# A change to a kernel

A Trainium2 kernel in raw Bass. Each change is traced through the code before it is run; then its result is given, and at the end why.

## The inputs

From the reference program:

~~~python
D_MODEL = 1024
BATCH = 1
SEQ = 512
DEPTH = 2
N_MIXERS = 2
N_SSD_LAYERS = (DEPTH + 1) // 2
N_DSA_LAYERS = DEPTH // 2
EPS = 1e-6
SSD_EXPAND = 2
SSD_D_INNER = SSD_EXPAND * D_MODEL
SSD_HEAD_DIM = 64
SSD_HEADS = SSD_D_INNER // SSD_HEAD_DIM
SSD_GROUPS = 8
SSD_HEADS_PER_GROUP = SSD_HEADS // SSD_GROUPS
SSD_STATE = 128
SSD_CONV = 4
SSD_CHUNK = 128
SSD_GN = SSD_GROUPS * SSD_STATE
SSD_CONV_DIM = SSD_D_INNER + 2 * SSD_GN
SSD_PROJ = SSD_D_INNER + SSD_CONV_DIM + SSD_HEADS
ATT_HEADS = 16
ATT_KV_HEADS = 4
ATT_Q_PER_KV = ATT_HEADS // ATT_KV_HEADS
ATT_HEAD_DIM = 64
IDX_HEADS = 8
IDX_HEAD_DIM = 64
TOPK_MAX = 256
Q_BLOCK = 128
DSA_Q_END = ATT_HEADS * ATT_HEAD_DIM
DSA_K_END = DSA_Q_END + ATT_KV_HEADS * ATT_HEAD_DIM
DSA_V_END = DSA_K_END + ATT_KV_HEADS * ATT_HEAD_DIM
DSA_QI_END = DSA_V_END + IDX_HEADS * IDX_HEAD_DIM
DSA_KI_END = DSA_QI_END + IDX_HEAD_DIM
DSA_PROJ = DSA_KI_END + IDX_HEADS
MOE_GROUPS = 4
MOE_EXPERTS_PER_GROUP = 4
MOE_TOPK = 2
~~~

The reference program's inputs, by name, type and shape:

~~~text
x: float32 [1, 512, 1024]
c: float32 [1, 1024]
ada_w: float32 [2, 1024, 6144]
ada_b: float32 [2, 6144]
norm_mix: float32 [2, 1024]
norm_ffn: float32 [2, 1024]
ssd_w_in: float32 [1, 1024, 6176]
ssd_conv_w: float32 [1, 4, 4096]
ssd_conv_b: float32 [1, 4096]
ssd_dt_bias: float32 [1, 32]
ssd_a_log: float32 [1, 32]
ssd_d: float32 [1, 32]
ssd_norm: float32 [1, 2048]
ssd_w_out: float32 [1, 2048, 1024]
dsa_w_in: float32 [1, 1024, 2120]
dsa_q_norm: float32 [1, 64]
dsa_k_norm: float32 [1, 64]
dsa_w_out: float32 [1, 1024, 1024]
moe_w_group: float32 [2, 1024, 4]
moe_b_group: float32 [2, 4]
moe_w_expert: float32 [2, 1024, 16]
moe_b_expert: float32 [2, 16]
moe_w1: float32 [2, 16, 1024, 256]
moe_w3: float32 [2, 16, 1024, 256]
moe_w2: float32 [2, 16, 256, 1024]
~~~

## The kernel

This version passes the check below. Parts that the changes do not touch are left out, as marked.

~~~python
from contextlib import ExitStack
import numpy as np
import concourse.bass as bass
from concourse import mybir
F32 = mybir.dt.float32
I32 = mybir.dt.int32
ALU = mybir.AluOpType
ACT = mybir.ActivationFunctionType
AX = mybir.AxisListType
P = 128
D = 1024
SEQ = 512
NT = SEQ // P
KD = D // P
# ... lines 15 to 18 left out
G = 8
HEADS = 32
HD = 64
# ... lines 22 to 34 left out
OFF_QI, OFF_KI, OFF_WI = 1536, 2048, 2112
NG, EG = 4, 4
NE = NG * EG
FH = 256
HALF = P // 2
NP = NE // 2
OVER = 2 * SEQ // (HALF + 1)
NB = NP + OVER
OVER_AT = tuple(range(HALF, SEQ, P))
ADA_SLOT = KD * D
EXPERT_SLOT = KD * 2 * FH + 2 * D
PER_USE = {
    "n_sq": NT, "n_rs": 1, "n_xn": NT, "n_col": 1, "n_tr": KD, "n_ev0": KD // 2, "n_ev1": KD // 2,
# ... lines 48 to 58 stand in the diff
def build(nc, t):
    with ExitStack() as ctx:
        def sb(name, shape, dt=F32):
# ... lines 62 to 74 stand in the diff
            return not isinstance(value, int) or value > 0
        def chunks_before(u):
            tt, kv = u // 4, u % 4
            return 4 * (tt * (tt + 1) // 2) + kv * (tt + 1) + u // 2
        def xo_bank(tt, hh):
# ... lines 80 to 91 stand in the diff
        ident = sb("ident", [P, P])
        upto = sb("upto", [P, P])
        after = sb("after", [P, P])
        before = sb("before", [P, P])
# ... lines 96 to 113 left out
        work = sb("work", [P, 18944])
        class Carve:
            def __init__(self):
                self.at = 0
            def __call__(self, *shape, dt=F32):
# ... lines 119 to 125 left out
                    v = v.rearrange("p (a b) -> p a b", b=shape[1])
                if len(shape) == 3:
# ... lines 128 to 134 stand in the diff
        cv = Carve()
        yT = cv(CT, SEQ)
        zs = [cv(NT, GC) for _ in range(2)]
        upad_at = cv.at
# ... lines 139 to 156 left out
        xbcT = [xn_flat[:, i * 2048:(i + 1) * 2048].rearrange("p (a b) -> p a b", b=SEQ) for i in range(2)]
        mv = Carve()
        xg = [mv(D) for _ in range(2)]
        xgT = [mv(KD, P) for _ in range(2)]
# ... lines 161 to 167 stand in the diff
        lg = mv(NT, NG + NE)
        gsh, cand, goh, ein, oh1, oh2, m4 = (mv(NT, 4) for _ in range(7))
        prod = mv(NT, NE)
        picked = [mv(2, NT, NE) for _ in range(3)]
        M = mv(2, NT, NE)
        MM, rank, toff = (mv(NT, NE) for _ in range(3))
        g1, g2, g3, wc1, wc2, mx1, mx2 = (mv(NT) for _ in range(7))
        tot, over, cumi, base2 = (mv(NE) for _ in range(4))
        past = mv(NT, NE)
# ... lines 177 to 188 stand in the diff
        qT = av(8, SEQ)
        kT = av(KVH, SEQ)
        qiT = av(4, SEQ)
        kiT = av(SEQ)
# ... lines 193 to 204 left out
        nmx, rinv = av(4, 4), av(QH)
        rsum = av(2, QH)
# ... lines 207 to 214 stand in the diff
        late_sum = [zs[1].rearrange("p a b -> p (a b)"), work[:, upad_at:upad_at + D]]
        wq = [ada_buf[:, i * 4096:(i + 1) * 4096].rearrange("p (k f) -> p k f", k=KD) for i in range(2)]
        wkv = wts[:, 0:4096].rearrange("p (k f) -> p k f", k=KD)
        wqi = wts[:, 4096:8192].rearrange("p (k f) -> p k f", k=KD)
# ... lines 219 to 221 left out
        dsa_in = t["dsa_w_in"][0].rearrange("(p k) n -> p k n", k=KD)
# ... lines 223 to 228 left out
        def overflow(eng, l):
            eng.wait_ge(sem(f"over_ids.{l}"), count(f"over_ids.{l}", 1))
# ... lines 231 to 241 stand in the diff
            def load_ada(i, buf, s):
                sp.dma_start(buf, ada_d[i // 6, i % 6]).then_inc(s, 16)
            def load_group(g, par):
                s = sem(f"group_w{par}")
                for dst, col, n in ((0, OFF_X, GC), (GC, OFF_B, NS), (GC + NS, OFF_C, NS), (GC + 2 * NS, OFF_Z, GC)):
                    sp.dma_start(gw[par][:, :, dst:dst + n], w_in[:, :, bass.DynSlice(g * n + col, n)]).then_inc(s, 16)
# ... lines 248 to 264 left out
            def load_expert(l, e, s):
                for i, w in enumerate(("moe_w1", "moe_w3")):
                    src = t[w][l].rearrange("e (p k) f -> e p k f", k=KD)[bass.DynSlice(e, 1)].rearrange("o p k f -> (o p) k f")
                    sp.dma_start(w13[s][:, i], src).then_inc(sem(f"exp13_{s}.{l}"), 16)
            def load_w2(l, e, s):
                src = t["moe_w2"][l].rearrange("e (p k) n -> e p k n", k=2)[bass.DynSlice(e, 1)].rearrange("o p k n -> (o p) k n")
                sp.dma_start(w2s[s], src).then_inc(sem(f"exp2_{s}.{l}"), 16)
            for g in range(G):
                if g == G - 1:
                    sp.wait_ge(sem("pe_z"), NT * G)
                    for n in range(2):
                        load_wo(n)
                    for e in range(2):
                        load_expert(0, e, e)
# ... lines 279 to 286 stand in the diff
            sp.wait_ge(sem("d_late"), 1)
            load_ada(11, ada[0], sem("ada_in"))
            for n in range(3, 8):
                sp.wait_ge(sem("pe_wo"), n - 1)
                load_wo(n)
                if n == 5:
                    sp.wait_ge(sem("d_late"), 2)
# ... lines 294 to 326 stand in the diff
                sp.dma_start(qkw[i * HD:(i + 1) * HD, 1:2], t["dsa_k_norm"].rearrange("o (d a) -> d (o a)", a=1)).then_inc(sem("wqi_in"), 16)
            sp.dma_start(wiw, dsa_in[:, :, OFF_WI:OFF_WI + IH]).then_inc(sem("wqi_in"), 16)
            for i in range(2):
                sp.dma_start(wq[i], dsa_in[:, :, OFF_Q + i * 512:OFF_Q + (i + 1) * 512]).then_inc(sem("wq_in"), 16)
            sp.dma_start(wkv, dsa_in[:, :, OFF_K:OFF_K + 512]).then_inc(sem("wkv_in"), 16)
# ... lines 332 to 344 left out
            for i in range(NT):
                sp.wait_ge(sem("x_up.4"), count("x_up.4", i + 1))
# ... lines 347 to 349 left out
        def _(pool):
# ... lines 351 to 394 left out
            def step(g, j, par, last):
# ... lines 396 to 401 left out
                if j < NT - 1:
                    pool.wait_ge(sem("d_xdt"), m + 1)
                    if due(g * (NT - 1) + j):
                        pool.wait_ge(sem("pe_st"), count("pe_st", g * (NT - 1) + j))
                    pool.tensor_tensor(xd.rearrange("p (h d) -> p h d", d=HD), xdt.rearrange("p (h d) -> p h d", d=HD),
                                       bc(dte[:, j, bass.DynSlice(g * JH, JH)], HD), ALU.mult).then_inc(sem("p_xd"), 1)
                pool.wait_ge(sem("d_y"), count("d_y", m + 1))
                pool.wait_ge(sem("d_zs"), m + 1)
# ... lines 410 to 430 left out
            def moe(l):
                norm(1 + 2 * l)
                pool.wait_ge(sem(f"xn_stored.{l}"), count(f"xn_stored.{l}", 16))
                pool.wait_ge(sem(f"d_idx.{l}"), count(f"d_idx.{l}", 1))
                filling = overflow(pool, l)
                def gather(b):
                    if due(2 * (b - 1)):
                        pool.wait_ge(sem(f"pe_t.{l}"), count(f"pe_t.{l}", 2 * (b - 1)))
                    pool.indirect_dma_start(xg[b % 2], None, xn_dram[l],
# ... lines 440 to 453 stand in the diff
                                                bass.IndirectOffsetOnAxis(ap=sloti[:, c, tt:tt + 1], axis=0)
                                                ).then_inc(sem(f"yg_{tt}.{l}"), 16)
                return filling
            moe(0)
# ... lines 458 to 465 left out
        def _(pe):
            credit(pe, [n for n in CREDIT if n[:2] == "pe"])
            def mm(out, lhsT, rhs, k, n):
                return pe.matmul(out, lhsT, rhs, start=(k == 0), stop=(k == n - 1))
# ... lines 470 to 473 left out
            def norm(i):
                pe.wait_ge(sem(f"n_xn.{i}"), count(f"n_xn.{i}", NT))
                for k in range(KD):
# ... lines 477 to 480 left out
                    last.then_inc(sem(f"n_tr.{i}"), 1)
# ... lines 482 to 484 left out
            def gate(i, banks):
                for k in range(KD):
                    last = pe.matmul(bank[banks[k // 4]][:, (k % 4) * P:(k % 4 + 1) * P],
                                     modcol[:, 3 * i + 2, k:k + 1].broadcast_to([P, P]), ident[:], start=True, stop=True)
                    if k % 4 == 3:
                        last.then_inc(sem(f"pe_gate.{i}"), 1)
            pe.wait_ge(sem("consts"), 1)
            pe.wait_ge(sem("par_in"), 160)
# ... lines 493 to 506 left out
            def project_x(gn, par, j):
                n = gn * NT + j
                if due(n - 1):
                    pe.wait_ge(sem("a_xe"), n - 1)
                for k in range(KD):
                    last = mm(bank[j % 2][:], gw[par][:, k, j * P:(j + 1) * P], hT[:, k, :], k, KD)
                last.then_inc(sem("pe_x"), 1)
            def project_z(gn, par, j):
                n = gn * NT + j
                if due(n):
                    pe.wait_ge(sem("d_zs"), n)
# ... lines 518 to 534 left out
                last.then_inc(sem("pe_xt"), 1)
# ... lines 536 to 538 left out
                          ).then_inc(sem("pe_cb"), 1)
# ... lines 540 to 559 left out
                last.then_inc(sem("pe_y"), 1)
# ... lines 561 to 573 left out
            pe.wait_ge(sem("group_w0"), 64)
# ... lines 575 to 610 left out
            pe.wait_ge(sem("a_ye"), count("a_ye", G * NT))
            pe.wait_ge(sem("d_ad"), count("d_ad", G))
# ... lines 613 to 630 left out
            def moe(l):
# ... lines 632 to 642 left out
                pe.matmul(bank[5][:, 0:NT * NE], before[:], m2, start=True, stop=True)
                pe.matmul(bank[5][:, NT * NE:2 * NT * NE], ones[:], m2, start=True, stop=True).then_inc(sem(f"pe_rank.{l}"), 1)
                pe.wait_ge(sem(f"d_r.{l}"), count(f"d_r.{l}", 1))
# ... lines 646 to 653 stand in the diff
                        for k in range(4):
                            kk_ = hh * 4 + k
                            last = pe.transpose(bank[hh][:, k * P:(k + 1) * P], xg[par][:, kk_:D:KD], ident[:])
                        last.then_inc(sem(f"pe_t.{l}"), 1)
                def rows_ready(b):
                    pe.wait_ge(sem(f"t_ev0.{l}"), count(f"t_ev0.{l}", b + 1))
# ... lines 660 to 681 stand in the diff
                    for k in range(2):
                        last = pe.transpose(bank[4][:, k * P:(k + 1) * P], hid[:, k:FH:2], ident[:])
                    last.then_inc(sem(f"pe_ht.{l}"), 1)
                def hidden_ready(b):
# ... lines 686 to 757 stand in the diff
            for j in range(5):
# ... lines 759 to 769 left out
            def index(tt):
# ... lines 771 to 773 left out
                for h in range(IH):
# ... lines 775 to 777 left out
                    rows = slice((h % 2) * HD, (h % 2 + 1) * HD)
# ... lines 779 to 813 left out
            def scores(u):
                tt, kv = u // 4, u % 4
                w = (tt + 1) * P
                for i in range(4):
                    h = 4 * kv + i
                    rows = slice((h % 2) * HD, (h % 2 + 1) * HD)
# ... lines 820 to 823 left out
            def turn_weights(u):
                tt = u // 4
                base = chunks_before(u)
# ... lines 827 to 856 left out
            def project_out(tt, q):
                hh = q // 2
# ... lines 859 to 884 left out
        def _(act):
# ... lines 886 to 891 left out
                        act.wait_ge(sem("x_up"), (i - 1) * NT + tt + 1)
# ... lines 893 to 900 left out
            s = sem("par_in")
# ... lines 902 to 911 left out
            act.wait_ge(sem("c_in"), 16)
# ... lines 913 to 919 left out
            def conv_in(gn, par, j):
# ... lines 921 to 923 left out
                act.wait_ge(sem("pe_x"), n + 1)
# ... lines 925 to 927 left out
                act.activation(cacc[j % 2], bank[j % 2][:], ACT.Identity, bias=gp[par][:, j, 4:5],
                               scale=gp[par][:, j, 3:4]).then_inc(sem("a_xe"), 1)
            def conv_tanh(gn, j):
                n = gn * NT + j
                act.wait_ge(sem("d_cv"), n + 1)
                act.activation(th[j % 2], cacc[j % 2], ACT.Tanh).then_inc(sem("a_th"), 1)
            def z_tanh(gn, j):
                n = gn * NT + j
                act.wait_ge(sem("pe_z"), n + 1)
                if due(n):
                    act.wait_ge(sem("d_zs"), n)
                act.activation(zt, bank[2][:, 0:GC], ACT.Tanh, scale=0.5).then_inc(sem("a_zt"), 1)
# ... lines 940 to 986 left out
            def moe(l):
                i = 1 + 2 * l
                squares(i)
                act.wait_ge(sem(f"x_up.{i}"), count(f"x_up.{i}", NT))
                s = sem(f"rt_in.{l}")
                act.dma_start(rtw[:, :, 0:NG], t["moe_w_group"][l].rearrange("(p k) n -> p k n", k=KD)).then_inc(s, 16)
# ... lines 993 to 999 stand in the diff
                act.wait_ge(sem(f"d_g.{l}"), count(f"d_g.{l}", 1))
# ... lines 1001 to 1007 stand in the diff
                    for k in range(4):
# ... lines 1009 to 1015 stand in the diff
                    act.activation(mth, bank[2 + par][:, 0:FH], ACT.Tanh, scale=0.5).then_inc(sem(f"a_mt.{l}"), 1)
                def hidden_turned(b):
                    act.wait_ge(sem(f"pe_ht.{l}"), count(f"pe_ht.{l}", b + 1))
# ... lines 1019 to 1071 stand in the diff
                copy(qiT[:, j, :] if j < 4 else kiT, bank[j % 2][:]).then_inc(sem("a_qi"), 1)
            def rectify(tt):
# ... lines 1074 to 1112 left out
            def turned_weights(u):
                base = chunks_before(u)
                if due(u // 2):
                    act.wait_ge(sem("pe_pv"), u // 2)
                for c in range(u // 4 + 1):
                    act.wait_ge(sem("pe_pt"), base + c + 1)
                    copy(PT[u % 2][:, c, :], bank[4 + (base + c) % 2][:]).then_inc(sem("a_pt"), 1)
# ... lines 1120 to 1135 left out
        def _(dve):
# ... lines 1137 to 1176 left out
            def gate(i, banks, dst):
                for hh in range(2):
                    dve.wait_ge(sem(f"pe_gate.{i}"), count(f"pe_gate.{i}", hh + 1))
                    dve.tensor_copy(dst.rearrange("p (q k) -> p k q", k=KD)[:, 4 * hh:4 * hh + 4, :],
                                    bank[banks[hh]][:].rearrange("p (k q) -> p k q", k=4)).then_inc(sem(f"d_gate.{i}"), 1)
# ... lines 1182 to 1187 left out
                dve.wait_ge(sem("par_in"), 160)
# ... lines 1189 to 1231 left out
                dve.wait_ge(sem("a_xe"), n + 1)
# ... lines 1233 to 1236 left out
                ins.then_inc(sem("d_cv"), 1)
            def conv_silu(gn, par, j):
                n = gn * NT + j
                dve.wait_ge(sem("a_th"), n + 1)
# ... lines 1241 to 1243 left out
                dve.wait_ge(sem("a_zt"), n + 1)
                stt(zs[par][:, j], zt, 1.0, bank[2][:, 0:GC], ALU.add, ALU.mult).then_inc(sem("d_zs"), 1)
# ... lines 1246 to 1255 left out
                    dve.wait_ge(sem("pe_xt"), m + 1)
                    dve.tensor_tensor(heads(xdt), heads(bank[3][:, 0:GC]), bc(dt[:, j, hs], HD), ALU.mult).then_inc(sem("d_xdt"), 1)
# ... lines 1258 to 1264 left out
                    dve.wait_ge(sem("pe_cb"), m + 1)
# ... lines 1266 to 1269 left out
                    dve.wait_ge(sem("pe_y"), m + 1)
# ... lines 1271 to 1311 left out
            for tt in range(NT):
                dve.wait_ge(sem("pe_wo"), CT // 2 - 2 + tt + 1)
                for hh in range(2):
                    half = slice(hh * 512, (hh + 1) * 512)
# ... lines 1316 to 1324 left out
            def moe(l):
# ... lines 1326 to 1392 left out
                dve.tensor_copy(idx, bank[6][:, 0:NB]).then_inc(sem(f"d_idx.{l}"), 1)
# ... lines 1394 to 1403 left out
                dve.reciprocal(g1, g1)
# ... lines 1405 to 1411 stand in the diff
                    for k in range(4):
# ... lines 1413 to 1477 stand in the diff
            dve.drain()
# ... lines 1479 to 1541 left out
            def output(tt, hh):
                half = slice(hh * 512, (hh + 1) * 512)
                dve.wait_ge(sem("pe_xo"), 2 * tt + hh + 1)
                dve.tensor_tensor(xo[hh], xo_bank(tt, hh)[:], gatebc1[:, half], ALU.mult).then_inc(sem("d_xo"), 1)
                dve.drain()
                ins = dve.tensor_tensor(x[:, tt, half], x[:, tt, half], xo[hh], ALU.add)
                if hh == 1:
                    ins.then_inc(sem("x_up.3"), 1)
# ... lines 1550 to 1567 left out
def kernel(**inputs):
# ... lines 1569 to 1578 left out
    result = run_bass_kernel_spmd(nc, [arrays], core_ids=[0])
    return result.results[0]["out"]
~~~

## The check

Each version is built for the chip and then run in the instruction-level simulator with its race detector on. The run must end, and the outputs must be finite and agree with the reference within bounds. A version can fail by a data race, a semaphore race, a deadlock, NaN or inf, wrong values, a read of memory that it has not written, or a refusal by the build. The simulator fills memory that was never written with NaN and refuses most reads of bytes that still belong to an earlier tile.

## Change 1, to the kernel above

~~~diff
--- before.py
+++ after.py
@@ -48,11 +48,17 @@
     "pe_gate": 2, "d_gate": 2, "x_up": NT,
     "xn_stored": 16, "rt_in": 64, "pe_rt": 1, "d_g": 1, "d_e": 1, "a_r": 2, "d_m": 1, "pe_rank": 1, "d_r": 1,
     "pe_idx": 1, "d_idx": 1, "over_ids": 1,
-    **{f"exp13_{s}": 32 * (NP // 2 + (OVER + 3 - s) // 4) for s in range(4)},
-    **{f"exp2_{s}": 16 * (NP // 2 + (OVER + 3 - s) // 4) for s in range(4)},
-    "y_stored_0": 16 * ((NB + 1) // 2), "y_stored_1": 16 * (NB // 2),
-    "pe_t": 2 * NB, "t_ev0": NB, "t_ev1": NB, "pe_h": NB, "a_mt": NB, "d_hid": NB, "pe_ht": NB, "a_ht": NB, "pe_o": NB,
-    "d_yo": NB, "yg_0": 32, "yg_1": 32, "yg_2": 32, "yg_3": 32,
+    "yg_0": 32, "yg_1": 32, "yg_2": 32, "yg_3": 32,
+}
+BY_LAYER = ("pe_t", "t_ev0", "t_ev1", "pe_h", "a_mt", "d_hid", "pe_ht", "a_ht", "pe_o", "d_yo",
+            *(f"y_stored_{i}" for i in range(2)), *(f"exp13_{s}" for s in range(6)), *(f"exp2_{s}" for s in range(6)))
+SECOND_LIFE = {
+    **{f"exp13_{s}.1": (f"ada_first0{s}", 16) for s in range(4)}, "exp13_4.1": ("ada_first10", 16), "exp13_5.1": ("ada_first11", 16),
+    "exp2_0.1": ("group_w0", 16 * G * 2), "exp2_1.1": ("group_w1", 16 * G * 2), "exp2_2.1": ("wo_in0", 64), "exp2_3.1": ("wo_in1", 64),
+    "exp2_4.1": ("ada_first12", 16), "exp2_5.1": ("ada_first13", 16), "y_stored_0.1": ("c_in", 16), "y_stored_1.1": ("par_in", 160),
+    "pe_t.1": ("pe_x", G * NT), "t_ev0.1": ("d_cv", G * NT), "t_ev1.1": ("a_xe", G * NT), "pe_h.1": ("pe_y", G * NT),
+    "a_mt.1": ("a_th", G * NT), "d_hid.1": ("d_zs", G * NT), "pe_ht.1": ("pe_xt", G * NT), "a_ht.1": ("a_zt", G * NT),
+    "pe_o.1": ("pe_cb", G * NT), "d_yo.1": ("d_xdt", G * NT),
 }
 CREDIT = ("pe_df", "pe_st", "pe_yt", "d_bt", "a_ex", "a_yn", "a_ye", "d_skip", "d_cb", "d_w", "d_y", "d_st", "d_mu",
           "d_ad", "p_y")
@@ -62,13 +68,17 @@
             return ctx.enter_context(nc.sbuf_tensor(name, shape, dt))
         sems = {}
         def sem(name):
-            name = name.split(".")[0]
+            if name.split(".")[0] not in BY_LAYER:
+                name = name.split(".")[0]
+            name = SECOND_LIFE.get(name, (name, 0))[0]
             if name not in sems:
-                sems[name] = ctx.enter_context(nc.semaphore(name))
+                sems[name] = ctx.enter_context(nc.semaphore(name.replace(".", "_l")))
             return sems[name]
         def count(name, value):
             base, _, use = name.partition(".")
-            if use:
+            if use and base in BY_LAYER:
+                value = value + SECOND_LIFE.get(name, (name, 0))[1]
+            elif use:
                 value = value + (int(use) - (base == "x_up")) * PER_USE[base]
             return value + (base in CREDIT)
         def due(value):
@@ -80,12 +90,19 @@
             return bank[6] if tt == NT - 1 and hh == 1 else bank[7]
         def xo_freed(tt, hh):
             return 2 * tt if tt == NT - 1 else 2 * tt + hh
+        def over_slot(ob):
+            return (2 * (NP % 3) + ob) % 6
+        def over_freed(ob):
+            return NP - 3 + ob // 2 + 1 if ob < 6 else NP + ob - 6 + 1
+        def over_use(ob):
+            s = over_slot(ob)
+            return sum(1 for p in range(NP) if p % 3 == s // 2) + sum(1 for o in range(ob) if over_slot(o) == s)
         def credit(eng, names):
             for name in names:
                 eng.sem_inc(sem(name), 1)
         bank = [ctx.enter_context(nc.psum_tensor(f"bank{i}", [P, 512], F32)) for i in range(8)]
         xn_dram = [nc.dram_tensor(f"xn_rows{l}", (SEQ, D), F32, kind="Internal").ap() for l in range(2)]
-        y_dram = nc.dram_tensor("slot_rows", ((NB + 1) * P, D), F32, kind="Internal").ap()
+        y_dram = nc.dram_tensor("slot_rows", (NB * P, D), F32, kind="Internal").ap()
         x = sb("x_res", [P, NT, D])
         xn = sb("xn", [P, NT, D])
         wts = sb("wts", [P, 4 * EXPERT_SLOT])
@@ -128,7 +145,7 @@
                     v = v.rearrange("p (a b c) -> p a b c", b=shape[1], c=shape[2])
                 return v
         xn_flat = xn[:].rearrange("p t d -> p (t d)")
-        slot = [wts[:, i * EXPERT_SLOT:(i + 1) * EXPERT_SLOT] for i in range(4)]
+        slot = [wts[:, i * EXPERT_SLOT:(i + 1) * EXPERT_SLOT] for i in range(4)] + [work[:, 18944 - EXPERT_SLOT:]]
         ada_buf = wts[:, 2 * EXPERT_SLOT:2 * EXPERT_SLOT + ADA_SLOT]
         hT_flat = wts[:, 2 * EXPERT_SLOT + ADA_SLOT:]
         hT = hT_flat.rearrange("p (k t) -> p k t", k=KD)
@@ -161,7 +178,8 @@
         mth, mh1, hid = mv(FH), mv(FH), mv(FH)
         hidT = mv(2, P)
         yo = [mv(D) for _ in range(2)]
-        yg = [[mv(D) for _ in range(2)] for _ in range(2)] + [xg, [v.rearrange("p k t -> p (k t)") for v in xgT]]
+        yg = [[slot[4][:, (2 * i + c) * D:(2 * i + c + 1) * D] for c in range(2)] for i in range(2)] + [
+            xg, [v.rearrange("p k t -> p (k t)") for v in xgT]]
         gatebc = mv(D)
         rtw = mv(KD, NG + NE)
         rtb = mv(NG + NE)
@@ -177,12 +195,14 @@
         first, slf, rowf, blk = (mv(2, NT) for _ in range(4))
         sloti = mv(2, NT, dt=I32)
         rowi = mv(2, NT, dt=I32)
-        R = mv(8, P)
+        R = xg[0].rearrange("p (n r) -> p n r", n=8)
         Bm = mv(8, NB)
         idx = mv(NB, dt=I32)
         ovt = mv(OVER, NE)
         ovf = mv(OVER)
         ovi = mv(OVER + 1, dt=I32)
+        low_w2 = work[:, 18944 - EXPERT_SLOT - 2 * D:18944 - EXPERT_SLOT]
+        assert mv.at <= 18944 - EXPERT_SLOT - 2 * D, mv.at
         av = Carve()
         qkn = av(QH * HD + 2 * KVH * HD)
         V = av(NT, KVH * HD)
@@ -207,8 +227,12 @@
         gatebc1 = av(D)
         Sm = [xn_flat[:, i * 2048:(i + 1) * 2048].rearrange("p (a b) -> p a b", b=SEQ) for i in range(2)]
         sqs = xn_flat[:, 0:QK_HEADS * HD]
-        w13 = [s[:, 0:KD * 2 * FH].rearrange("p (w k f) -> p w k f", w=2, k=KD) for s in slot]
-        w2s = [s[:, KD * 2 * FH:].rearrange("p (k n) -> p k n", k=2) for s in slot]
+        up_parts = [s[:, 0:KD * 2 * FH] for s in slot]
+        down_parts = [s[:, KD * 2 * FH:] for s in slot]
+        up_parts.insert(4, xn_flat)
+        down_parts.insert(4, low_w2)
+        w13 = [s.rearrange("p (w k f) -> p w k f", w=2, k=KD) for s in up_parts]
+        w2s = [s.rearrange("p (k n) -> p k n", k=2) for s in down_parts]
         gw = [s.rearrange("p (k f) -> p k f", k=KD) for s in slot[0:2]]
         wo_ssd = [hT_flat[:, i * 2048:(i + 1) * 2048].rearrange("p (c n) -> p c n", c=2) for i in range(2)]
         ada = [ada_buf.rearrange("p (k n) -> p k n", k=KD), yT.rearrange("p c t -> p (c t)").rearrange("p (k n) -> p k n", k=KD)]
@@ -231,11 +255,6 @@
             return eng.value_load(ovi[0:1, OVER:OVER + 1], min_val=0, max_val=OVER)
         def filled(eng, filling, ob):
             return eng.If(ob < filling)
-        def top_up(eng, filling, per_block):
-            for ob in range(OVER):
-                with eng.If(filling < ob + 1):
-                    for name, n in per_block:
-                        eng.sem_inc(sem(name.format(par=ob % 2, slot=ob % 4)), n)
         block = ctx.enter_context(nc.Block())
         @block.sync
         def _(sp):
@@ -279,8 +298,8 @@
                         load_w2(0, e, e)
                 ssd_loads(g, g % 2, g >= G - 2)
                 if g == 0:
-                    for n in range(0, (OVER + 1) * P, SEQ):
-                        rows = min(SEQ, (OVER + 1) * P - n)
+                    for n in range(0, OVER * P, SEQ):
+                        rows = min(SEQ, OVER * P - n)
                         sp.dma_start(y_dram[NP * P + n:NP * P + n + rows, :], t["x"][0, 0:rows, :]).then_inc(sem("rows_set"), 16)
             sp.wait_ge(sem("pe_wo"), 1)
             load_wo(2)
@@ -294,33 +313,35 @@
                     load_expert(0, 2, 2)
                     load_w2(0, 2, 2)
             def moe_loads(l):
+                sp.wait_ge(sem(f"x_up.{1 + 2 * l}"), count(f"x_up.{1 + 2 * l}", NT))
+                load_expert(l, 5, 5)
+                load_w2(l, 5, 5)
+                sp.wait_ge(sem(f"xn_stored.{l}"), count(f"xn_stored.{l}", 16))
+                sp.wait_ge(sem(f"n_tr.{1 + 2 * l}"), count(f"n_tr.{1 + 2 * l}", KD))
+                load_expert(l, 4, 4)
+                load_w2(l, 4, 4)
                 sp.wait_ge(sem(f"pe_rt.{l}"), count(f"pe_rt.{l}", 1))
                 load_expert(l, 3, 3)
                 load_w2(l, 3, 3)
-                with sp.Fori(0, NP // 2 - 1) as i:
-                    for par in range(2):
-                        sp.wait_ge(sem(f"pe_h.{l}"), count(f"pe_h.{l}", i * 2 + par + 1))
-                        for side in range(2):
-                            load_expert(l, i * 4 + 2 * par + side + 4, 2 * par + side)
-                        sp.wait_ge(sem(f"pe_o.{l}"), count(f"pe_o.{l}", i * 2 + par + 1))
-                        for side in range(2):
-                            load_w2(l, i * 4 + 2 * par + side + 4, 2 * par + side)
+                for p in range(3, NP):
+                    sp.wait_ge(sem(f"pe_h.{l}"), count(f"pe_h.{l}", p - 2))
+                    for side in range(2):
+                        load_expert(l, 2 * p + side, 2 * (p % 3) + side)
+                    sp.wait_ge(sem(f"pe_o.{l}"), count(f"pe_o.{l}", p - 2))
+                    for side in range(2):
+                        load_w2(l, 2 * p + side, 2 * (p % 3) + side)
                 filling = overflow(sp, l)
-                with sp.Fori(0, (OVER + 3) // 4) as i:
-                    for q in range(4):
-                        ob = i * 4 + q
-                        with filled(sp, filling, ob):
-                            e = sp.value_load(ovi[0:1, bass.DynSlice(ob, 1)], min_val=0, max_val=NE - 1)
-                            freed = ob + NP - (1, 2, 2, 3)[q]
-                            sp.wait_ge(sem(f"pe_h.{l}"), count(f"pe_h.{l}", freed))
-                            load_expert(l, e, q)
-                            sp.wait_ge(sem(f"pe_o.{l}"), count(f"pe_o.{l}", freed))
-                            load_w2(l, e, q)
-                return filling
-            filling = moe_loads(0)
+                for ob in range(OVER):
+                    with filled(sp, filling, ob):
+                        e = sp.value_load(ovi[0:1, ob:ob + 1], min_val=0, max_val=NE - 1)
+                        sp.wait_ge(sem(f"pe_h.{l}"), count(f"pe_h.{l}", over_freed(ob)))
+                        load_expert(l, e, over_slot(ob))
+                        sp.wait_ge(sem(f"pe_o.{l}"), count(f"pe_o.{l}", over_freed(ob)))
+                        load_w2(l, e, over_slot(ob))
+            moe_loads(0)
+            sp.wait_ge(sem("d_fin"), 1)
+            sp.dma_start(wqi, dsa_in[:, :, OFF_QI:OFF_QI + 512]).then_inc(sem("wqi_in"), 16)
             sp.wait_ge(sem("x_up.2"), count("x_up.2", NT))
-            top_up(sp, filling, (("exp13_{slot}", 32), ("exp2_{slot}", 16)))
-            sp.dma_start(wqi, dsa_in[:, :, OFF_QI:OFF_QI + 512]).then_inc(sem("wqi_in"), 16)
             for i in range(2):
                 sp.dma_start(kiw[:, :, i * HD:(i + 1) * HD], dsa_in[:, :, OFF_KI:OFF_KI + HD]).then_inc(sem("wqi_in"), 16)
                 sp.dma_start(qkw[i * HD:(i + 1) * HD, 0:1], t["dsa_q_norm"].rearrange("o (d a) -> d (o a)", a=1)).then_inc(sem("wqi_in"), 16)
@@ -440,14 +461,18 @@
                                             bass.IndirectOffsetOnAxis(ap=idx[:, b:b + 1], axis=0)).then_inc(sem(f"gath{l}_{b % 2}"), 16)
                 for b in range(NP):
                     gather(b)
-                for b in range(NP, NB):
-                    with pool.If(filling > b - NP):
-                        gather(b)
+                for first_ob in range(0, OVER, 5):
+                    with pool.If(filling > first_ob):
+                        for b in range(NP + first_ob, NP + first_ob + 5):
+                            with pool.If(filling > b - NP):
+                                gather(b)
                 for i in range(2):
                     pool.wait_ge(sem(f"y_stored_{i}.{l}"), count(f"y_stored_{i}.{l}", 16 * (NP // 2)))
-                for b in range(NP, NB):
-                    with pool.If(filling > b - NP):
-                        pool.wait_ge(sem(f"y_stored_{b % 2}.{l}"), count(f"y_stored_{b % 2}.{l}", 16 * (b // 2 + 1)))
+                for first_ob in range(0, OVER, 5):
+                    with pool.If(filling > first_ob):
+                        for b in range(NP + first_ob, NP + first_ob + 5):
+                            with pool.If(filling > b - NP):
+                                pool.wait_ge(sem(f"y_stored_{b % 2}.{l}"), count(f"y_stored_{b % 2}.{l}", 16 * (b // 2 + 1)))
                 for tt in range(NT):
                     for c in range(2):
                         pool.indirect_dma_start(yg[tt][c], None, y_dram,
@@ -646,8 +671,9 @@
                 for n in range(8):
                     last = mm(bank[6][:, 0:NB], R[:, n, :], Bm[:, n, :], n, 8)
                 last.then_inc(sem(f"pe_idx.{l}"), 1)
-                def turn_rows(b, par, n):
-                    pe.wait_ge(sem(f"gath{l}_{par}"), count(f"gath{l}_{par}", n * 16 + 16))
+                def turn_rows(b):
+                    par = b % 2
+                    pe.wait_ge(sem(f"gath{l}_{par}"), 16 * (b // 2) + 16)
                     for hh in range(2):
                         if due(b):
                             pe.wait_ge(sem(f"t_ev{hh}.{l}"), count(f"t_ev{hh}.{l}", b))
@@ -660,22 +686,25 @@
                     pe.wait_ge(sem(f"t_ev1.{l}"), count(f"t_ev1.{l}", b + 1))
                     if due(b - 1):
                         pe.wait_ge(sem(f"d_hid.{l}"), count(f"d_hid.{l}", b - 1))
-                def up_pair(b, par, n):
+                def up_pair(b):
+                    par, s = b % 2, 2 * (b % 3)
                     rows_ready(b)
                     for side in range(2):
-                        pe.wait_ge(sem(f"exp13_{2 * par + side}.{l}"), count(f"exp13_{2 * par + side}.{l}", n * 32 + 32))
+                        pe.wait_ge(sem(f"exp13_{s + side}.{l}"), count(f"exp13_{s + side}.{l}", 32 * (b // 3) + 32))
                     for k in range(KD):
                         for side in range(2):
                             half = slice(side * HALF, (side + 1) * HALF)
-                            last = mm(bank[2 + par][half, :], xgT[par][:, k, half], w13[2 * par + side][:, :, k, :], k, KD)
+                            last = mm(bank[2 + par][half, :], xgT[par][:, k, half], w13[s + side][:, :, k, :], k, KD)
                     last.then_inc(sem(f"pe_h.{l}"), 1)
-                def up_over(b, par, s, n):
+                def up_over(ob):
+                    b, s = NP + ob, over_slot(ob)
+                    par = b % 2
                     rows_ready(b)
-                    pe.wait_ge(sem(f"exp13_{s}.{l}"), count(f"exp13_{s}.{l}", n * 32 + 32))
+                    pe.wait_ge(sem(f"exp13_{s}.{l}"), count(f"exp13_{s}.{l}", 32 * over_use(ob) + 32))
                     for k in range(KD):
                         last = mm(bank[2 + par][:], xgT[par][:, k, :], w13[s][:, :, k, :], k, KD)
                     last.then_inc(sem(f"pe_h.{l}"), 1)
-                def turn_hidden(b, par):
+                def turn_hidden(b):
                     pe.wait_ge(sem(f"d_hid.{l}"), count(f"d_hid.{l}", b + 1))
                     if due(b):
                         pe.wait_ge(sem(f"a_ht.{l}"), count(f"a_ht.{l}", b))
@@ -686,72 +715,63 @@
                     pe.wait_ge(sem(f"a_ht.{l}"), count(f"a_ht.{l}", b + 1))
                     if due(b):
                         pe.wait_ge(sem(f"d_yo.{l}"), count(f"d_yo.{l}", b))
-                def down_pair(b, par, n):
+                def down_pair(b):
+                    s = 2 * (b % 3)
                     hidden_ready(b)
                     for side in range(2):
-                        pe.wait_ge(sem(f"exp2_{2 * par + side}.{l}"), count(f"exp2_{2 * par + side}.{l}", n * 16 + 16))
+                        pe.wait_ge(sem(f"exp2_{s + side}.{l}"), count(f"exp2_{s + side}.{l}", 16 * (b // 3) + 16))
                     for hh in range(2):
                         for k in range(2):
                             for side in range(2):
                                 half = slice(side * HALF, (side + 1) * HALF)
                                 last = mm(bank[6 + hh][half, :], hidT[:, k, half],
-                                          w2s[2 * par + side][:, k, hh * 512:(hh + 1) * 512], k, 2)
+                                          w2s[s + side][:, k, hh * 512:(hh + 1) * 512], k, 2)
                     last.then_inc(sem(f"pe_o.{l}"), 1)
-                def down_over(b, s, n):
+                def down_over(ob):
+                    b, s = NP + ob, over_slot(ob)
                     hidden_ready(b)
-                    pe.wait_ge(sem(f"exp2_{s}.{l}"), count(f"exp2_{s}.{l}", n * 16 + 16))
+                    pe.wait_ge(sem(f"exp2_{s}.{l}"), count(f"exp2_{s}.{l}", 16 * over_use(ob) + 16))
                     for hh in range(2):
                         for k in range(2):
                             last = mm(bank[6 + hh][:], hidT[:, k, :], w2s[s][:, k, hh * 512:(hh + 1) * 512], k, 2)
                     last.then_inc(sem(f"pe_o.{l}"), 1)
                 pe.wait_ge(sem(f"d_idx.{l}"), count(f"d_idx.{l}", 1))
-                turn_rows(0, 0, 0)
-                up_pair(0, 0, 0)
-                turn_rows(1, 1, 0)
-                up_pair(1, 1, 0)
-                turn_hidden(0, 0)
-                turn_rows(2, 0, 1)
-                down_pair(0, 0, 0)
-                def pair(i, turn_last):
-                    for par in range(2):
-                        b, n = i * 2 + par, i + par
-                        up_pair(b, par, i)
-                        turn_hidden(b - 1, 1 - par)
-                        if par == 0 or turn_last:
-                            turn_rows(b + 1, 1 - par, n)
-                        down_pair(b - 1, 1 - par, n - 1)
-                with pe.Fori(1, NP // 2 - 1) as i:
-                    pair(i, True)
-                pair(NP // 2 - 1, False)
+                turn_rows(0)
+                up_pair(0)
+                turn_rows(1)
+                for b in range(1, NP):
+                    up_pair(b)
+                    turn_hidden(b - 1)
+                    if b < NP - 1:
+                        turn_rows(b + 1)
+                    down_pair(b - 1)
                 filling = overflow(pe, l)
                 with filled(pe, filling, 0):
-                    turn_rows(NP, 0, NP // 2)
-                    up_over(NP, 0, 0, NP // 2)
-                turn_hidden(NP - 1, 1)
+                    turn_rows(NP)
+                    up_over(0)
+                turn_hidden(NP - 1)
                 with filled(pe, filling, 1):
-                    turn_rows(NP + 1, 1, NP // 2)
-                down_pair(NP - 1, 1, NP // 2 - 1)
-                with pe.Fori(0, (OVER + 3) // 4) as i:
-                    for q in range(4):
-                        ob = i * 4 + q
-                        b, par, ahead = ob + NP, q % 2, (q + 1) // 4
-                        with filled(pe, filling, ob + 1):
-                            up_over(b + 1, 1 - par, (q + 1) % 4, i + NP // 2 + ahead)
-                        with filled(pe, filling, ob):
-                            turn_hidden(b, par)
-                        with filled(pe, filling, ob + 2):
-                            turn_rows(b + 2, par, i * 2 + (q + 2) // 2 + NP // 2)
-                        with filled(pe, filling, ob):
-                            down_over(b, q, i + NP // 2)
-                return filling
+                    turn_rows(NP + 1)
+                down_pair(NP - 1)
+                for first_ob in range(0, OVER, 5):
+                    with filled(pe, filling, first_ob):
+                        for ob in range(first_ob, first_ob + 5):
+                            with filled(pe, filling, ob):
+                                if ob < OVER - 1:
+                                    with filled(pe, filling, ob + 1):
+                                        up_over(ob + 1)
+                                turn_hidden(NP + ob)
+                                if ob < OVER - 2:
+                                    with filled(pe, filling, ob + 2):
+                                        turn_rows(NP + ob + 2)
+                                down_over(ob)
             pe.wait_ge(sem("x_up.1"), count("x_up.1", NT))
             pe.wait_ge(sem("d_late"), 2)
             ada_columns(late_sum[0])
             ada_columns(late_sum[1], KD).then_inc(sem("pe_ada"), 1)
-            filling = moe(0)
+            moe(0)
             gate(2, (2, 3))
             norm(2)
-            top_up(pe, filling, (("pe_t", 2), ("pe_h", 1), ("pe_ht", 1), ("pe_o", 1)))
             hT_ready(2)
             pe.wait_ge(sem("wqi_in"), 16 * 8)
             pe.wait_ge(sem("d_gate.2"), count("d_gate.2", 2))
@@ -993,7 +1013,7 @@
                 act.dma_start(rtw[:, :, NG:], t["moe_w_expert"][l].rearrange("(p k) n -> p k n", k=KD)).then_inc(s, 16)
                 act.dma_start(rtb[:, 0:NG], row_bc(t["moe_b_group"][l], NG)).then_inc(s, 16)
                 act.dma_start(rtb[:, NG:], row_bc(t["moe_b_expert"][l], NE)).then_inc(s, 16)
-                act.wait_ge(sem("rows_set"), 16 * (-(-(OVER + 1) * P // SEQ)))
+                act.wait_ge(sem("rows_set"), 16 * (-(-OVER * P // SEQ)))
                 act.wait_ge(sem(f"n_xn.{i}"), count(f"n_xn.{i}", NT))
                 act.dma_start(xn_dram[l].rearrange("(t p) d -> p t d", p=P), xn[:]).then_inc(sem(f"xn_stored.{l}"), 16)
                 norm(i)
@@ -1001,7 +1021,8 @@
                 act.activation(gsh, gsh, ACT.Exp).then_inc(sem(f"a_r.{l}"), 1)
                 act.wait_ge(sem(f"d_e.{l}"), count(f"d_e.{l}", 1))
                 act.activation(g2, g2, ACT.Exp).then_inc(sem(f"a_r.{l}"), 1)
-                def turned(b, par):
+                def turned(b):
+                    par = b % 2
                     act.wait_ge(sem(f"pe_t.{l}"), count(f"pe_t.{l}", b * 2 + 2))
                     if due(b - 1):
                         act.wait_ge(sem(f"pe_h.{l}"), count(f"pe_h.{l}", b - 1))
@@ -1009,7 +1030,8 @@
                         act.activation(xgT[par][:, 4 + k, :], bank[1][:, k * P:(k + 1) * P], ACT.Identity,
                                        bias=modcol[:, 3 * i, 4 + k:5 + k], scale=acol[:, i, 4 + k:5 + k])
                     act.drain().then_inc(sem(f"t_ev1.{l}"), 1)
-                def gate_tanh(b, par):
+                def gate_tanh(b):
+                    par = b % 2
                     act.wait_ge(sem(f"pe_h.{l}"), count(f"pe_h.{l}", b + 1))
                     if due(b):
                         act.wait_ge(sem(f"d_hid.{l}"), count(f"d_hid.{l}", b))
@@ -1019,53 +1041,41 @@
                     if due(b):
                         act.wait_ge(sem(f"pe_o.{l}"), count(f"pe_o.{l}", b))
                     copy(hidT.rearrange("p a b -> p (a b)"), bank[4][:, 0:2 * P]).then_inc(sem(f"a_ht.{l}"), 1)
-                def result(b, par):
+                def result(b):
                     act.wait_ge(sem(f"d_yo.{l}"), count(f"d_yo.{l}", b + 1))
-                    act.dma_start(y_dram.rearrange("(b p) d -> b p d", p=P)[bass.DynSlice(b, 1)].rearrange("o p d -> (o p) d"),
-                                  yo[par]).then_inc(sem(f"y_stored_{par}.{l}"), 16)
+                    act.dma_start(y_dram[b * P:(b + 1) * P, :], yo[b % 2]).then_inc(sem(f"y_stored_{b % 2}.{l}"), 16)
                 act.wait_ge(sem(f"d_idx.{l}"), count(f"d_idx.{l}", 1))
-                turned(0, 0)
-                gate_tanh(0, 0)
-                turned(1, 1)
-                gate_tanh(1, 1)
-                hidden_turned(0)
-                turned(2, 0)
-                result(0, 0)
-                def pair(i, turn_last):
-                    for par in range(2):
-                        b = i * 2 + par
-                        gate_tanh(b, par)
-                        hidden_turned(b - 1)
-                        if par == 0 or turn_last:
-                            turned(b + 1, 1 - par)
-                        result(b - 1, 1 - par)
-                with act.Fori(1, NP // 2 - 1) as ii:
-                    pair(ii, True)
-                pair(NP // 2 - 1, False)
+                turned(0)
+                gate_tanh(0)
+                turned(1)
+                for b in range(1, NP):
+                    gate_tanh(b)
+                    hidden_turned(b - 1)
+                    if b < NP - 1:
+                        turned(b + 1)
+                    result(b - 1)
                 filling = overflow(act, l)
                 with filled(act, filling, 0):
-                    turned(NP, 0)
-                    gate_tanh(NP, 0)
+                    turned(NP)
+                    gate_tanh(NP)
                 hidden_turned(NP - 1)
                 with filled(act, filling, 1):
-                    turned(NP + 1, 1)
-                result(NP - 1, 1)
-                with act.Fori(0, (OVER + 1) // 2) as ii:
-                    for par in range(2):
-                        ob = ii * 2 + par
-                        b = ob + NP
-                        with filled(act, filling, ob + 1):
-                            gate_tanh(b + 1, 1 - par)
-                        with filled(act, filling, ob):
-                            hidden_turned(b)
-                        with filled(act, filling, ob + 2):
-                            turned(b + 2, par)
-                        with filled(act, filling, ob):
-                            result(b, par)
-                return filling
-            filling = moe(0)
+                    turned(NP + 1)
+                result(NP - 1)
+                for first_ob in range(0, OVER, 5):
+                    with filled(act, filling, first_ob):
+                        for ob in range(first_ob, first_ob + 5):
+                            with filled(act, filling, ob):
+                                if ob < OVER - 1:
+                                    with filled(act, filling, ob + 1):
+                                        gate_tanh(NP + ob + 1)
+                                hidden_turned(NP + ob)
+                                if ob < OVER - 2:
+                                    with filled(act, filling, ob + 2):
+                                        turned(NP + ob + 2)
+                                result(NP + ob)
+            moe(0)
             squares(2)
-            top_up(act, filling, (("t_ev1", 1), ("a_mt", 1), ("a_ht", 1), ("y_stored_{par}", 16)))
             norm(2)
             for j in range(5):
                 act.wait_ge(sem("pe_qi"), j + 1)
@@ -1405,7 +1415,8 @@
                 dve.drain()
                 ts_(wc1, g1, 0.5, None, ALU.mult)
                 tt_(wc2, wc1, g2, ALU.mult)
-                def turned(b, par):
+                def turned(b):
+                    par = b % 2
                     dve.wait_ge(sem(f"pe_t.{l}"), count(f"pe_t.{l}", b * 2 + 1))
                     if due(b - 1):
                         dve.wait_ge(sem(f"pe_h.{l}"), count(f"pe_h.{l}", b - 1))
@@ -1413,65 +1424,60 @@
                         dve.tensor_scalar(xgT[par][:, k, :], bank[0][:, k * P:(k + 1) * P], acol[:, i, k:k + 1],
                                           modcol[:, 3 * i, k:k + 1], ALU.mult, ALU.add)
                     dve.drain().then_inc(sem(f"t_ev0.{l}"), 1)
-                def hidden(b, par):
+                def hidden(b):
+                    par = b % 2
                     dve.wait_ge(sem(f"a_mt.{l}"), count(f"a_mt.{l}", b + 1))
                     stt(mh1, mth, 1.0, bank[2 + par][:, 0:FH], ALU.add, ALU.mult)
                     dve.drain()
                     if due(b):
                         dve.wait_ge(sem(f"pe_ht.{l}"), count(f"pe_ht.{l}", b))
                     dve.tensor_tensor(hid, mh1, bank[2 + par][:, FH:2 * FH], ALU.mult).then_inc(sem(f"d_hid.{l}"), 1)
-                def result(b, par, n):
+                def result(b):
+                    par = b % 2
                     dve.wait_ge(sem(f"pe_o.{l}"), count(f"pe_o.{l}", b + 1))
-                    if due(n * 16):
-                        dve.wait_ge(sem(f"y_stored_{par}.{l}"), count(f"y_stored_{par}.{l}", n * 16))
+                    if due(b // 2):
+                        dve.wait_ge(sem(f"y_stored_{par}.{l}"), count(f"y_stored_{par}.{l}", 16 * (b // 2)))
                     dve.tensor_tensor(yo[par][:, 0:512], bank[6][:], gatebc[:, 0:512], ALU.mult)
                     dve.tensor_tensor(yo[par][:, 512:], bank[7][:], gatebc[:, 512:], ALU.mult)
                     dve.drain().then_inc(sem(f"d_yo.{l}"), 1)
-                turned(0, 0)
-                hidden(0, 0)
-                turned(1, 1)
-                hidden(1, 1)
-                turned(2, 0)
-                result(0, 0, 0)
-                def pair(i, turn_last):
-                    for par in range(2):
-                        b, n = i * 2 + par, i + par
-                        hidden(b, par)
-                        if par == 0 or turn_last:
-                            turned(b + 1, 1 - par)
-                        result(b - 1, 1 - par, n - 1)
-                with dve.Fori(1, NP // 2 - 1) as ii:
-                    pair(ii, True)
-                pair(NP // 2 - 1, False)
+                turned(0)
+                hidden(0)
+                turned(1)
+                for b in range(1, NP):
+                    hidden(b)
+                    if b < NP - 1:
+                        turned(b + 1)
+                    result(b - 1)
                 filling = overflow(dve, l)
                 with filled(dve, filling, 0):
-                    turned(NP, 0)
-                    hidden(NP, 0)
+                    turned(NP)
+                    hidden(NP)
                 with filled(dve, filling, 1):
-                    turned(NP + 1, 1)
-                result(NP - 1, 1, NP // 2 - 1)
-                with dve.Fori(0, (OVER + 1) // 2) as ii:
-                    for par in range(2):
-                        ob = ii * 2 + par
-                        b, n = ob + NP, ii + NP // 2
-                        with filled(dve, filling, ob + 1):
-                            hidden(b + 1, 1 - par)
-                        with filled(dve, filling, ob + 2):
-                            turned(b + 2, par)
-                        with filled(dve, filling, ob):
-                            result(b, par, n)
+                    turned(NP + 1)
+                result(NP - 1)
+                for first_ob in range(0, OVER, 5):
+                    with filled(dve, filling, first_ob):
+                        for ob in range(first_ob, first_ob + 5):
+                            with filled(dve, filling, ob):
+                                if ob < OVER - 1:
+                                    with filled(dve, filling, ob + 1):
+                                        hidden(NP + ob + 1)
+                                if ob < OVER - 2:
+                                    with filled(dve, filling, ob + 2):
+                                        turned(NP + ob + 2)
+                                result(NP + ob)
                 if l == 0:
-                    gate(2, (2, 3), gatebc1)
+                    dve.drain().then_inc(sem("d_fin"), 1)
                 for tt in range(NT):
                     dve.wait_ge(sem(f"yg_{tt}.{l}"), count(f"yg_{tt}.{l}", 32))
                     stt(x[:, tt], yg[tt][0], wc1[:, tt:tt + 1], x[:, tt], ALU.mult, ALU.add)
                     dve.drain()
                     stt(x[:, tt], yg[tt][1], wc2[:, tt:tt + 1], x[:, tt], ALU.mult, ALU.add
                         ).then_inc(sem(f"x_up.{2 + 2 * l}"), 1)
-                return filling
-            filling = moe(0)
+                if l == 0:
+                    gate(2, (2, 3), gatebc1)
+            moe(0)
             norm(2)
-            top_up(dve, filling, (("t_ev0", 1), ("d_hid", 1), ("d_yo", 1)))
             dve.wait_ge(sem("pe_wi"), 1)
             dve.tensor_scalar(wi.rearrange("p t h -> p (t h)"), bank[2][:, 0:NT * IH], IH ** -0.5, None, ALU.mult).then_inc(sem("d_wi"), 1)
             dve.tensor_copy(sel[:, 0, 0:P], causal[:])
~~~

### Trace

**1. Hunks in order.**
- PER_USE, BY_LAYER, SECOND_LIFE: MoE semaphores become per layer. Layer 1 takes over finished semaphores with a starting offset.
- sem/count: name mapping and offsets.
- over_slot, over_freed, over_use: six-slot arithmetic. `y_dram` loses one block.
- slot[4] on `work`; yg[0] and yg[1] move into slot[4]; R moves onto xg[0]; `low_w2` is added. w13 and w2s get six entries.
- top_up is removed. SP: `rows_set`, new moe_loads, `d_fin` before the wqi load.
- Pool: grouped Ifs. PE, ACT and DVE: pair loops unrolled, overflow Ifs nested.
- DVE: `gate(2)` moves behind the x update.

**2. Space.** EXPERT_SLOT = 8·512 + 2048 = 6144. slot[4] = work[12800:18944] and low_w2 = work[10752:12800]. The mv carve is: xg 2048, xgT 2048, mth/mh1/hid 768, hidT 256, yo 2048, gatebc 1024 (8192); rtw 160, rtb 20, lg 80, seven small 112, prod 64, picked 384 (9012); M 128, MM/rank/toff 192, g's 28, tot etc. 64, past 64, first etc. 32, sloti and rowi 16 (9536); Bm 184, idx 23, ovt 240, ovf 15, ovi 16 (10014). The assert needs at most 10752, so it holds. xn_flat is 4·1024 = 4096 = KD·2·FH, so its view fits.

**3. Block counts.** OVER = 1024//65 = 15 and NB = 23. `y_dram` has 2944 rows; the fill covers 1024 + 1920 = 2944. It issues 512, 512, 512, 384: four DMAs, 64 increments, and ACT waits for 16·4 = 64. An expert's first overflow block needs at least 65 of the 1024 rows and each further one 128 more, so at most 15 blocks overflow and block 23 is never needed. The range(first_ob, first_ob+5) groups end at exactly 14.

**4. Pair slots.** Pair p uses slots 2(p%3) and +1. Experts 0 to 5 go to slots 0 to 5. For p=3 SP waits pe_h ≥ 1 (pair 0 read) and pe_o ≥ 1; for p=7, pe_h ≥ 5, pair 4, which held slots 2 and 3. PE waits exp13 ≥ 32(b//3)+32: b=0 gives 32, b=5 gives 64, b=7 gives 96. Slot 2 is loaded for pairs 1, 4, 7, so 96 is right. A reload starts only after the earlier load was consumed, so the shared-semaphore ambiguity the Trainium skill describes under "Why a DMA increments its semaphore by 16" does not arise between reloads.

**5. Overflow slots.** over_slot: ob 0→4, 1→5, 2→0, 5→3, 6→4, 14→0. over_freed(0) = 6, after pair 5 (slots 4, 5). ob 2 gives 7, ob 4 gives 8, ob 6 gives 9, which is block 8 done. over_use(0) = 2 (pairs 2 and 5), wait 96. over_use(2) = 3, wait 128. over_use(6) = 2+1 = 3, wait 128. All match the load counts.

**6. Can SP and PE block each other?** p=5 needs pe_o ≥ 3, which is down_pair(2) after up_pair(3), whose load was issued at p=3. ob 6 needs pe_o 9, i.e. down_over(0), placed after up_over(1), loaded already. The chain always leans backward. ACT and DVE keep the former order: turned(0), gate/hidden(0), turned(1), gate/hidden(1), turned(2), result(0).

**7. Slot 5 load.** It waits x_up.1 = 4 in layer 0 and 12 in layer 1. Does anything still use work[12800:]? In layer 0 the late ada work is behind SP's own wait for d_late 2, and the SSD outputs are finished by x_up. In layer 1 the last xo read carries x_up.3. The scratch that `squares` writes is in left-out lines, so that overlap cannot be checked here.

**8. Slot 4 load.** up part is xn, down part 10752:12800. late_sum[1] = work[10240:11264] overlaps low_w2 by 512 columns. PE reads it in `ada_columns(late_sum[1], KD)` before moe(0), hence before its n_tr.1 increments. The Trainium skill's TensorE page says matmuls complete in program order. SP waits n_tr for KD, which covers both that read and the xn transposes; xn_stored ≥ 16 covers the DMA store of xn.

**9. Shifted mv against late_sum[0] = work[9216:10240].** rank through ovi now lie on it. They come from routing, which needs the logits behind pe_rt, after ada_columns on PE. rtw (8192:8352) lies on zs[0], not late_sum[0]; its DMA is behind `act.wait_ge(x_up..., NT)`. gatebc (7168:8192) lies on yT; DVE writes it after pe_gate, after the wo matmuls on PE.

**10. R on xg[0].** PE reads R for bank[6]; pe_idx follows; DVE copies idx and raises d_idx; Pool waits d_idx before gather(0). That closes the overwrite. R's writer is left out.

**11. yg in slot[4].** Pool waits y_stored 64 per parity and each filled block's further count before gathering. A stored block implies d_yo and pe_o, so every w13[5] read is over. DVE's `result(b)` waits 16·(b//2): b=2 gives 16, b=22 gives 176. Only one store per yo buffer is in flight.

**12. gate(2) move.** gatebc1 may share bytes with yg; it is now written after the waits for all yg tiles and the stt reads. PE's gate writes banks 2 and 3 after turn_hidden waited for the last d_hid. PE does not wait for DVE's gate before it finishes moe(0); norm(2) then needs x_up.2, which DVE signals before gate, so no cycle appears.

**13. d_fin.** It follows the last DVE result, so pe_o is complete and wts[4096:8192] is free. SP has issued all overflow loads by its order. The remaining weights still wait x_up.2. Does an unfilled SP read `ovi` late? ovi at 9998 falls in qiT (8704:10752); ACT writes qiT after pe_qi, which needs wqi_in from SP after its read.

**14. Second life.** Offsets: pe_x, a_xe, d_cv, d_zs, a_zt, a_th, pe_cb, pe_y, pe_xt, d_xdt each 32, consistent with their n+1 and m+1 waits; none is in CREDIT. group_w0: four groups × 64 = 256 = 16·8·2. par_in 160 and c_in 16 match their waits. wo_in: four loads per parity, 64 if one DMA each. The ada_first increments are left out, so 16 each cannot be confirmed. Each `.1` use comes after the SSD phase. Layer 0 names start at 0, so removing top_up leaves no stale total: layer 1 no longer depends on the skipped blocks. `due` sees raw counts, and in layer 1 the skipped first waits would guard only against layer 0's blocks, whose uses of the buffers ended before x_up.3.

**15. Build.** Unrolling puts 15 value_loads per layer on SP. The Trainium skill does not say how registers are allocated, so this stays a residual risk. Operands and engines are unchanged in kind.

**16. Weighing.** No fault follows from the printed lines. The riskiest new access is the expert-4 load over xn and low_w2, closed by `sp.wait_ge(sem(f"n_tr...` with KD and the xn_stored wait. Left-out scratch, ada_first totals and register pressure remain as doubt. The forecast is a pass.

Verdict before the run: it passes the check (chance of passing: 76 in 100).

### Result

The version passed the check. It also gave the right result on a Trainium2 chip.

## Why change 1 passed

A near version failed with a data race:

~~~text
RaceCondition: Single-core race (core 0)
WRITE(xn) without proper synchronization with prior op READ(xn) which is PE instruction #1213, but this WRITE is only synchronized with PE instructions through #1212. The current op is SDMA packets on HWDGE queue of SP (qSPDynamicHW) engines 0,1,2,3,4,5,6,7,8,9,10,11,12,13,14,15 (#75 on engine 0).
Prior Instruction I-3162 :  PE Matmult wait:S[n_xn]>=8 out=[dt.float32@bank0_set:[[512, 128], [1, 128]]] in=[dt.float32@ident_set:[[128, 128], [1, 128]], dt.float32@xn_set:[[4096, 128], [8, 128]]] start_tensor_calc=True stop_tensor_calc=True is_transpose=True tile_size=(128, 128) tile_position=(0, 0) 
[cut]
~~~

From that version to this one:

~~~diff
--- before.py
+++ after.py
@@ -318,4 +318,5 @@
                 load_w2(l, 5, 5)
                 sp.wait_ge(sem(f"xn_stored.{l}"), count(f"xn_stored.{l}", 16))
+                sp.wait_ge(sem(f"n_tr.{1 + 2 * l}"), count(f"n_tr.{1 + 2 * l}", KD))
                 load_expert(l, 4, 4)
                 load_w2(l, 4, 4)
~~~

The easiest place to break is the early load of expert 4. `up_parts.insert(4, xn_flat)` puts its up weights in `xn`, the buffer the norm's PE transposes read. The rule, from the message and the code, is that this DMA must be ordered after every one of those reads.

`sp.wait_ge(sem(f"xn_stored.{l}"), ...)` does not do that. The store behind it starts once `n_xn` is up, so it orders the load after the store, not after PE. The line that holds it is `sp.wait_ge(sem(f"n_tr.{1 + 2 * l}"), count(f"n_tr.{1 + 2 * l}", KD))`: each group of transposes ends in `last.then_inc(sem(f"n_tr.{i}"), 1)`, and KD is 8.

The near version lacks only that line. Its message names a write of `xn` on the SP queue against PE #1213, a transpose that reads `xn` into bank0, with the write ordered only through #1212. That is the missing PE edge.

The same wait also covers the 512 columns that `low_w2` (10752:12800) shares with `late_sum[1]` (10240:11264), since PE reads the latter in `ada_columns` before `moe(0)` and, by the TensorE page, matmuls complete in program order.

The trace in hindsight. The forecast was right. Step 8 decided it: it named both the `n_tr` wait for the transposes and `xn_stored` for the store, and step 16 ranked this access as the riskiest. Steps 7, 10 and 14 leaned on left-out lines: the scratch of `squares`, the writer of R, and the `ada_first` and `wo_in` totals. The simulator pass settles those doubts for the checked input, together with step 15's register doubt; the chip run gave the right result. Overflow paths the input did not fill are not run.

To carry over. When a weight prefetch is moved onto a buffer that PE still transposes from, check that the load's queue waits for PE's own last read, not only for the DMA store of the same buffer.
